# A change to a kernel

A Trainium2 kernel in raw Bass. Each change is traced through the code before it is run; then its result is given, and at the end why.

## The inputs

From the reference program:

~~~python
D_MODEL = 1024
BATCH = 1
SEQ = 1024
DEPTH = 1
CHUNK = 64
D_MIX = D_MODEL
DN_HEADS = 4
DN_HEAD_DIM = 128
DN_WIDTH = DN_HEADS * DN_HEAD_DIM
SHORT_CONV = 4
POOL_WIDTH = D_MIX - DN_WIDTH
POOL_WINDOWS = (2, 4, 8, 16)
POOL_GROUPS = len(POOL_WINDOWS)
POOL_GROUP_DIM = POOL_WIDTH // POOL_GROUPS
D_FF = ((8 * D_MODEL // 3) + 127) // 128 * 128
FFN_CONV = 3
EPS = 1e-6
IN_COLS = 4 * DN_WIDTH + 2 * DN_HEADS + POOL_WIDTH
kernel_name = 'hybrid_deltanet_multipool_convffn'
_drawn_inputs = setup_inputs
def setup_inputs(seed: int = 0) -> dict:
    key = jax.random.key(seed)
    ks = jax.random.split(key, 20)
    f32 = jnp.float32
    nrm = lambda k, shape, scale: jax.random.normal(k, shape, f32) * scale
    x = jax.random.normal(ks[0], (BATCH, SEQ, D_MODEL), f32)
    norm1_w = 1.0 + nrm(ks[1], (DEPTH, D_MODEL), 0.02)
    w_in = nrm(ks[2], (DEPTH, D_MODEL, IN_COLS), D_MODEL ** -0.5)
    conv_qkv_w = nrm(ks[3], (DEPTH, SHORT_CONV, 3 * DN_WIDTH), SHORT_CONV ** -0.5)
    a_log = jnp.log(jax.random.uniform(ks[4], (DEPTH, DN_HEADS), f32, 1.0, 16.0))
    dt = jnp.exp(jax.random.uniform(ks[5], (DEPTH, DN_HEADS), f32, math_log(1e-3), math_log(0.1)))
    dt_bias = dt + jnp.log(-jnp.expm1(-dt))
    onorm_w = 1.0 + nrm(ks[6], (DEPTH, DN_HEAD_DIM), 0.02)
    pool_w = nrm(ks[7], (DEPTH, POOL_GROUPS, POOL_GROUP_DIM, POOL_GROUP_DIM), POOL_GROUP_DIM ** -0.5)
    pool_b = nrm(ks[8], (DEPTH, POOL_GROUPS, POOL_GROUP_DIM), 0.01)
    pool_scale = 1.0 + nrm(ks[9], (DEPTH, POOL_WIDTH), 0.02)
    w_out = nrm(ks[10], (DEPTH, D_MIX, D_MODEL), D_MIX ** -0.5)
    norm2_w = 1.0 + nrm(ks[11], (DEPTH, D_MODEL), 0.02)
    w_up = nrm(ks[12], (DEPTH, D_MODEL, 2 * D_FF), D_MODEL ** -0.5)
    ffn_conv_w = nrm(ks[13], (DEPTH, FFN_CONV, 2 * D_FF), FFN_CONV ** -0.5)
    ffn_conv_b = nrm(ks[14], (DEPTH, 2 * D_FF), 0.01)
    w_down = nrm(ks[15], (DEPTH, D_FF, D_MODEL), D_FF ** -0.5)
    final_norm_w = 1.0 + nrm(ks[16], (D_MODEL,), 0.02)
    return {'x': x, 'norm1_w': norm1_w, 'w_in': w_in, 'conv_qkv_w': conv_qkv_w,
            'a_log': a_log, 'dt_bias': dt_bias, 'onorm_w': onorm_w, 'pool_w': pool_w,
            'pool_b': pool_b, 'pool_scale': pool_scale, 'w_out': w_out, 'norm2_w': norm2_w,
            'w_up': w_up, 'ffn_conv_w': ffn_conv_w, 'ffn_conv_b': ffn_conv_b,
            'w_down': w_down, 'final_norm_w': final_norm_w}
def setup_inputs(seed=0):
    import zlib
    import numpy as np
    out = dict(_drawn_inputs(seed))
    spreads = {}
    factors = {'norm1_w': 3.208,
     'onorm_w': 22.995,
     'pool_b': 8.0,
     'pool_scale': 18.905,
     'norm2_w': 13.2,
     'ffn_conv_b': 27.12,
     'final_norm_w': 8.161}
    for name, (base, spread) in spreads.items():
        noise = np.random.default_rng([zlib.crc32(name.encode()), seed]).standard_normal(out[name].shape)
        drawn = base * np.exp(spread * noise) if base else spread * noise
        out[name] = __import__('jax').numpy.asarray(drawn.astype(out[name].dtype))
    for name, factor in factors.items():
        out[name] = (out[name] * factor).astype(out[name].dtype)
    return out
~~~

## The kernel

This version passes the check below. Parts that the changes do not touch are left out, as marked.

~~~python
from contextlib import ExitStack
import concourse.bass as bass
import numpy as np
from concourse import mybir
F32 = mybir.dt.float32
F32R = mybir.dt.float32r
I32 = mybir.dt.int32
ALU = mybir.AluOpType
ACT = mybir.ActivationFunctionType
P = 128
BANK = 512
CHUNK = 64
HEADS = 4
# ... lines 14 to 16 left out
LEVELS = 5
# ... lines 18 to 22 left out
def block_program(nc, x, norm1_w, w_in, conv_qkv_w, a_log, dt_bias, onorm_w, pool_w, pool_b,
                  pool_scale, w_out, norm2_w, w_up, ffn_conv_w, ffn_conv_b, w_down, final_norm_w, out):
    SEQ, D = x.shape[1], x.shape[2]
    KT = D // P
    TT = SEQ // P
    HALF = SEQ // 2
    DN = HEADS * P
    PG = len(POOL_WINDOWS)
    FT = w_down.shape[1] // P
    FG = FT // 2
# ... lines 33 to 42 left out
    with ExitStack() as ctx:
        def sb(name, shape, dt=F32):
            return ctx.enter_context(nc.sbuf_tensor(name, shape, dt))
        def sem(name):
            return ctx.enter_context(nc.semaphore(name))
        a_hi = sb("a_hi", [P, KT, SEQ], F32R)
        with nc.sbuf_tensor("a_lo", [P, KT, SEQ], F32R) as a_lo:
# ... lines 50 to 57 left out
        B_WORDS = 18432
        with ExitStack() as early:
            early.enter_context(nc.sbuf_tensor("early_gap", [P, 6 * SEQ], F32))
            rows = early.enter_context(nc.sbuf_tensor("rows", [P, 11, P], F32))
            col_i = early.enter_context(nc.sbuf_tensor("col_i", [P, CHUNK], I32))
            row_i = early.enter_context(nc.sbuf_tensor("row_i", [P, CHUNK], I32))
            xor_i = early.enter_context(nc.sbuf_tensor("xor_i", [P, CHUNK], I32))
            shift_i = early.enter_context(nc.sbuf_tensor("shift_i", [P, 6, CHUNK], I32))
            wba = early.enter_context(nc.sbuf_tensor("wba", [P, KT, 8], F32))
            wba_hi = early.enter_context(nc.sbuf_tensor("wba_hi", [P, KT, 8], F32R))
            wba_lo = early.enter_context(nc.sbuf_tensor("wba_lo", [P, KT, 8], F32R))
            ba_T = early.enter_context(nc.sbuf_tensor("ba_T", [8, SEQ], F32))
            ba = early.enter_context(nc.sbuf_tensor("ba", [P, 8, TT], F32))
            sc = early.enter_context(nc.sbuf_tensor("sc", [P, 6, HEADS, TT], F32))
        with ExitStack() as late:
            h2_hi = late.enter_context(nc.sbuf_tensor("h2_hi", [P, KT, SEQ], F32R))
            h2_lo = late.enter_context(nc.sbuf_tensor("h2_lo", [P, KT, SEQ], F32R))
            with nc.sbuf_tensor("normed", [P, 2, D], F32) as normed:
# ... lines 76 to 78 left out
        dn_all = sb("dn_all", [P, B_WORDS])
        used = [0]
        def dn(words):
            used[0] += words
            assert used[0] <= B_WORDS
            return dn_all[:, used[0] - words:used[0]]
        raw = dn(3 * SEQ).rearrange("p (j t) -> p j t", j=3)
        qkv = dn(3 * SEQ).rearrange("p (j t) -> p j t", j=3)
        qg = dn(SEQ)
        wT = dn(SEQ)
        v_tok = dn(SEQ)
# ... lines 90 to 95 stand in the diff
        gam = dn(2 * TT * CHUNK).rearrange("p (a n) -> p a n", a=2)
        gti = dn(TT * CHUNK)
        aqkT = dn(TT * CHUNK)
        tmp = dn(TT * CHUNK)
        state = dn(P)
        v_new = dn(P)
# ... lines 102 to 109 stand in the diff
        ring_hi01 = sb("ring_hi01", [P, 2, D], F32R)
        ring_lo01 = sb("ring_lo01", [P, 2, D], F32R)
        ring_hi = [ring_hi01[:, 0, :], ring_hi01[:, 1, :], ring2_hi[:, :]]
# ... lines 113 to 118 left out
        ones = sb("ones", [P, P])
        tri = sb("tri", [P, P])
        suf = sb("suf", [P, P])
        blk_ones = sb("blk_ones", [P, P])
        half_ones = sb("half_ones", [P, 2, P])
        m_le = sb("m_le", [P, CHUNK])
        m_gt = sb("m_gt", [P, CHUNK])
# ... lines 126 to 132 stand in the diff
        inv_pos = sb("inv_pos", [P, 16])
        decay_par = sb("decay_par", [P, 3, HEADS])
        beta = sb("beta", [P, HEADS, TT])
        g_tok = sb("g_tok", [P, HEADS, TT])
        beg = sb("beg", [P, HEADS, TT])
        ex = sb("ex", [P, 4, HEADS, TT])
        stats = sb("stats", [P, 3, TT])
        bias_q = sb("bias_q", [P, 1])
        eps_b = sb("eps_b", [P, 1])
        ps = ctx.enter_context(nc.psum_tensor("ps", [P, 8 * BANK], F32))
        def bank(b, n=1):
            return ps[:, b * BANK:(b + n) * BANK]
        x_in = [sem(f"x_in{t}") for t in range(TT)]
        stage_in = [sem(f"stage_in{s}") for s in range(2)]
        names = """rows_in ba_w_in par_in pool_w_in norm_row_in out_written
            iota_done cmp_done mask_done consts_done eps_done ident_done cols_T cols_done
            sq_done ln_done rstd_done normed_done normed_T h_hi h_lo ba_w_split ba_mm ba_evac ba_T_mm ba_done
            sc_act sc_dve cum_mm ex_done
            slab_hi slab_lo dense_done dense_evac
            conv_step silu_done pooled_step
# ... lines 153 to 159 stand in the diff
            final_sq final_ln final_r final_done""".split()
        S = {n: sem(n) for n in names}
        block = ctx.enter_context(nc.Block())
        def bc(scalars, n):
            return scalars.unsqueeze(2).to_broadcast([P, scalars.shape[1], n])
        def bm(mask, n=TT):
            return mask.unsqueeze(1).to_broadcast([P, n, CHUNK])
        def b3(ap, n=CHUNK):
            return ap.rearrange("p (b n) -> p b n", n=n)
# ... lines 169 to 174 left out
        def rows_of(par):
            return slice(CHUNK * par, CHUNK * par + CHUNK)
        GROUPS = [("proj", 0, j, h) for js in ((0, 1),) for h in range(2) for j in js]
# ... lines 178 to 279 left out
        def _(pool_):
# ... lines 281 to 293 left out
            def slab_lo(n):
                pool_.wait_ge(S["slab_hi"], n + 1)
                pool_.tensor_tensor(ring_lo[n % 2], stage[:, n % 2, :], ring_hi[n % 2].bitcast(F32),
                                    ALU.subtract).then_inc(S["slab_lo"], 1)
            def right_sides(h):
                pool_.wait_ge(S["ex_done"], 1)
                if h:
                    pool_.wait_ge(S["xt_upd"], 6 * h)
# ... lines 302 to 309 left out
            pool_.wait_ge(S["consts_done"], 8)
            for h in range(HEADS):
# ... lines 312 to 314 left out
                pool_.wait_ge(S["gam_done"], h + 1)
                if h:
                    pool_.wait_ge(S["aqk_done"], h)
                pool_.tensor_tensor(b3(gti), b3(gam[:, 1, :]), bm(m_le[:, :]), ALU.mult)\
                    .then_inc(S["gti_done"], 1)
                pool_.tensor_tensor(b3(gam[:, 0, :]), b3(gam[:, 0, :]), bm(m_pair[:, :]), ALU.mult)\
                    .then_inc(S["g1_done"], 1)
# ... lines 322 to 335 stand in the diff
            def ffn_lo(n, slot, ring):
                pool_.wait_ge(S["ffn_hi"], n)
                pool_.tensor_tensor(ring_lo[ring], stage[:, slot, :], ring_hi[ring].bitcast(F32),
                                    ALU.subtract).then_inc(S["ffn_lo"], 1)
            def act_lo_of(n, e, slot):
                pool_.wait_ge(S["act_hi_done"], n)
                pool_.tensor_tensor(act_lo[:, slot, :], up_conv[:, e, 0, :],
# ... lines 343 to 347 left out
            with pool_.Fori(0, (FG - 1) // 2) as m:
                for b in range(2):
                    par = (1 + b) % 2
# ... lines 351 to 356 left out
            last = 4 + 6 * (FG - 1)
            ffn_lo(last + 1, 0, 1)
            ffn_lo(last + 2, 1, SPARE)
            act_lo_of(2 * FG, 1, 2 * ((FG - 1) % 2) + 1)
        @block.scalar
        def _(act):
            act.dma_start(norm_row[:, :], norm1_w.to_broadcast([P, D])).then_inc(S["norm_row_in"], 16)
            act.dma_start(wba[:, :, :], w_in_k[:, :, 4 * DN:4 * DN + 2 * HEADS])\
# ... lines 365 to 373 stand in the diff
                               scale=1.0 / D, bias=eps_b[:, :]).then_inc(S["ln_done"], 1)
                act.wait_ge(S["ln_done"], n + 1)
                act.activation(stats[:, 2, t:t + 1], stats[:, 1, t:t + 1], ACT.Exp, scale=-0.5)\
                    .then_inc(S["rstd_done"], 1)
            def h_hi(n, t, dst, b):
# ... lines 379 to 387 left out
            def evacuate_to(n):
                while evacuated[0] < n:
                    g = evacuated[0]
                    kind, i, j, half = GROUPS[g]
                    act.wait_ge(S["dense_done"], g + 1)
                    src = bank(g % 2)
                    gp = PG - 1 - j
                    to_cat = cat[:, 4 * half:4 * half + 4, i if kind == "proj" else HEADS + gp, :]
                    if kind == "lin":
                        act.wait_ge(S["cols_done"], 2)
# ... lines 398 to 408 stand in the diff
                            if i:
                                act.wait_ge(S["conv_step"], 12 * (i - 1) + 4 * (j + 1))
                            dst = raw[:, j, half * HALF:(half + 1) * HALF]
                        else:
# ... lines 413 to 415 left out
                            dst = raw[:, j % 2, half * HALF:(half + 1) * HALF]
                        act.activation(dst, src, ACT.Copy).then_inc(S["dense_evac"], 1)
                    evacuated[0] += 1
                    if kind == "proj" and half == 1 and 4 * i + j + 2 < N_IN:
                        slab_hi(4 * i + j + 2)
# ... lines 421 to 430 stand in the diff
                    slab_hi(0)
                elif t == 4:
                    slab_hi(1)
                elif t == 7:
# ... lines 435 to 453 left out
            def square_o(h):
                act.wait_ge(S["o_evac"], 2 * (h + 1))
                act.wait_ge(S["v_new_done"], NCH * (h + 1))
                act.activation(v_tok, o_T, ACT.Square).then_inc(S["sqo_done"], 1)
            def norm_o(h):
# ... lines 459 to 462 left out
                act.activation(v_tok, v_tok, ACT.Exp, scale=-0.5).then_inc(S["r_o"], 1)
            for i in range(HEADS + 1):
                h = i - 1
                if h >= 0:
                    for s, (step, _) in enumerate(STEPS):
                        if s >= 2:
# ... lines 469 to 479 stand in the diff
                            act.wait_ge(S["sumsq_q_mm"], h + 1)
                            act.activation(k_be, bank(4, 2), ACT.Ln, bias=eps_b[:, :])\
                                .then_inc(S["lnq"], 1)
                            act.wait_ge(S["lnq"], h + 1)
                            act.activation(k_be, k_be, ACT.Exp, scale=-0.5, bias=bias_q[:, :])\
                                .then_inc(S["rq"], 1)
                        elif step == "norm_o":
                            if h:
# ... lines 488 to 493 stand in the diff
                            act.activation(k_d, k_d, ACT.Exp, scale=-0.5).then_inc(S["rk"], 1)
                        elif step == "decay":
                            act.wait_ge(S["decay_mm"], h + 1)
                            if h:
                                act.wait_ge(S["l1_done"], h)
                            act.activation(gam[:, :, :].rearrange("p a n -> p (a n)"), bank(4, 2), ACT.Exp)\
# ... lines 500 to 506 left out
                        elif step.startswith("level") and step.endswith("a"):
                            lv = int(step[5])
                            act.wait_ge(S["t1_mm"], LEVELS * h + lv + 1)
                            act.activation(t1, bank(2), ACT.Copy).then_inc(S["t1_evac"], 1)
                        elif step == "u":
                            act.wait_ge(S["u_mm"], h + 1)
                            act.activation(v_tok, bank(2, 2), ACT.Copy).then_inc(S["u_evac"], 1)
                        elif step == "w":
                            act.wait_ge(S["w_mm"], h + 1)
                            act.activation(wT, bank(4, 2), ACT.Copy).then_inc(S["w_evac"], 1)
                        elif step.startswith("chunk") and step.endswith("b"):
                            c = int(step[5:-1])
                            if c % 8 == 7:
                                q = c // 8
                                act.wait_ge(S["o_mm"], 2 * h + q + 1)
                                act.wait_ge(S["qg_done"], h + 1)
# ... lines 523 to 601 left out
            with act.Fori(0, (FG - 1) // 2) as m:
                for b in range(2):
                    par = (1 + b) % 2
# ... lines 605 to 608 left out
                    def ups(n):
                        e, gu, half = n // 4, (n // 2) % 2, n % 2
# ... lines 611 to 629 left out
            last = 4 + 6 * (FG - 1)
# ... lines 631 to 643 left out
                    .then_inc(S["final_r"], 1)
        @block.vector
# ... lines 646 to 687 stand in the diff
                                         norm_row[:, :], ALU.mult, ALU.mult)\
                   .then_inc(S["normed_done"], 1)
            def h_lo(n, t, hi, lo, b):
                dve.wait_ge(S["h_hi"], n + 1)
                c = slice(t * P, (t + 1) * P)
                dve.tensor_tensor(lo[:, :, c], b3(bank(b, 2), P), hi[:, :, c].bitcast(F32), ALU.subtract)\
                   .then_inc(S["h_lo"], 1)
            dve.wait_ge(S["norm_row_in"], 16)
            for t in range(TT):
# ... lines 697 to 706 stand in the diff
            dve.tensor_copy(ba[:, :, :], bank(7)[:, 0:8 * TT].rearrange("p (b c) -> p c b", c=8))\
               .then_inc(S["ba_done"], 1)
            dve.wait_ge(S["ba_done"], 1)
            dve.wait_ge(S["par_in"], 32)
            dve.tensor_tensor(sc[:, 1, :, :], ba[:, HEADS:2 * HEADS, :],
                              decay_par[:, 1, :].unsqueeze(2).to_broadcast([P, HEADS, TT]), ALU.add)\
# ... lines 713 to 725 left out
            dve.reciprocal(beta[:, :, :], sc[:, 0, :, :]).then_inc(S["sc_dve"], 1)
# ... lines 727 to 731 left out
            dve.reciprocal(sc[:, 0, :, :], sc[:, 4, :, :]).then_inc(S["sc_dve"], 1)
# ... lines 733 to 745 left out
            dve.scalar_tensor_tensor(g_tok[:, :, :], sc[:, 1, :, :], -1.0,
                                     decay_par[:, 2, :].unsqueeze(2).to_broadcast([P, HEADS, TT]),
                                     ALU.mult, ALU.mult).then_inc(S["sc_dve"], 1)
# ... lines 749 to 753 left out
            dve.tensor_tensor(pool_bias[:, :], cols[:, 8, 0:PG], cols[:, 9, 0:PG], ALU.mult)\
               .then_inc(S["cols_done"], 1)
            conv_at = [0]
            def conv_op(i, seen):
                j, tap = divmod(conv_at[0] - 12 * i, 4)
                if j >= 3 or INDEX[("proj", i, j, 1)] >= seen:
# ... lines 760 to 765 stand in the diff
                else:
                    dve.wait_ge(S["conv_step"], conv_at[0])
                    dve.scalar_tensor_tensor(qkv[:, j, tap:SEQ], raw[:, j, 0:SEQ - tap], w,
                                             qkv[:, j, tap:SEQ], ALU.mult, ALU.add)\
# ... lines 770 to 788 stand in the diff
                       .then_inc(S["pooled_step"], 1)
                    pool_at[:] = [j, n + 1, done + 2]
                else:
                    w = POOL_WINDOWS[PG - 1 - j]
                    dve.scalar_tensor_tensor(src[:, 0:w - 1], src[:, 0:w - 1], float(w),
                                             inv_pos[:, 0:w - 1], ALU.mult, ALU.mult)\
                       .then_inc(S["pooled_step"], 1)
                    dve.wait_ge(S["pooled_step"], done + 1)
# ... lines 797 to 804 left out
            def norm_o(h):
                dve.wait_ge(S["r_o"], h + 1)
                dve.tensor_tensor(o_T, o_T, v_tok, ALU.mult).then_inc(S["on_done"], 1)
# ... lines 808 to 813 stand in the diff
                    if step == "norm_o" and h:
                        norm_o(h - 1)
                    elif step == "vT":
                        dve.wait_ge(S["v_T_mm"], h + 1)
# ... lines 818 to 829 left out
                    elif step == "beta_kk":
# ... lines 831 to 836 left out
                        dve.tensor_tensor(ltT, bank(5), gam[:, 1, :], ALU.mult).then_inc(S["lt_done"], 1)
                        dve.wait_ge(S["g1_done"], 2 * h + 2)
                        dve.tensor_tensor(tmp, bank(5), gam[:, 0, :], ALU.mult)\
                           .then_inc(S["l1_done"], 1)
                        dve.wait_ge(S["l1_done"], h + 1)
                        dve.tensor_tensor(b3(xinv), bm(m_eq[:, :]), b3(tmp), ALU.subtract)\
# ... lines 843 to 853 stand in the diff
                        dve.wait_ge(S["erow_done"], h + 1)
                        dve.tensor_tensor(qg.rearrange("p (b a n) -> p b a n", a=2, n=CHUNK),
                                          qkv[:, 0, :].rearrange("p (b a n) -> p b a n", a=2, n=CHUNK),
                                          o_T.rearrange("p (a b n) -> p b a n", a=2, n=CHUNK), ALU.mult)\
                           .then_inc(S["qg_done"], 1)
                    elif step == "kT":
                        dve.wait_ge(S["k_T_mm"], h + 1)
                        dve.tensor_tensor(b3(k_be, P), b3(bank(4, 2), P), bc(beg[:, h, :], P), ALU.mult)\
# ... lines 862 to 874 stand in the diff
                            dve.wait_ge(S["s_upd"], (NCH + 1) * h)
                        dve.memset(state, 0.0).then_inc(S["s_upd"], 1)
                        fill(i, groups_done(i, s - 1))
                    elif step.startswith("chunk"):
                        c = int(step[5:-1])
                        r, blk = rows_of(c % 2), c // 2
                        if step.endswith("a"):
                            dve.wait_ge(S["v_mm"], NCH * h + c + 1)
                            if c == 0:
                                dve.wait_ge(S["u_evac"], h + 1)
                            dve.tensor_tensor(v_new[r, :], v_tok[r, blk * P:(blk + 1) * P],
                                              bank(6)[r, 0:P], ALU.subtract).then_inc(S["v_new_done"], 1)
# ... lines 887 to 896 left out
            def ot_lo(t):
                dve.wait_ge(S["ot_hi"], tile_split(t))
                dve.tensor_tensor(ring_lo[t % 2], res[:, t, :], ring_hi[t % 2].bitcast(F32),
                                  ALU.subtract).then_inc(S["ot_lo"], 1)
# ... lines 901 to 1005 left out
        def _(pe):
            def transpose_tile(n, b):
# ... lines 1008 to 1010 left out
                for k in range(KT):
                    last = pe.matmul(bank(b, 2)[:, k * P:(k + 1) * P], normed[:, n % 2, k * P:(k + 1) * P],
# ... lines 1013 to 1019 left out
            def dense(n, only_pass=HEADS, until=NG):
                for _ in range(n):
# ... lines 1022 to 1024 left out
                    kind, i, j, half = GROUPS[g]
                    c = slice(half * HALF, (half + 1) * HALF)
                    if u == 0:
                        if g >= 2:
                            pe.wait_ge(S["dense_evac"], g - 1)
                        if kind == "proj":
                            pe.wait_ge(S["slab_lo"], 4 * i + j + 1)
                            if i == 0:
                                pe.wait_ge(S["h_lo"], 4 * (half + 1))
# ... lines 1034 to 1036 left out
                    if kind == "lin":
                        last = pe.matmul(bank(g % 2), pool_wt[:, PG - 1 - j, :], raw[:, j % 2, c],
                                         start=True, stop=True)
                    else:
# ... lines 1041 to 1043 left out
                        last = pe.matmul(bank(g % 2), w[slot][:, ks], a[:, k, c], start=(u == 0),
                                         stop=(u == UNITS[g] - 1))
                    at[1] += 1
                    if at[1] == UNITS[g]:
                        last.then_inc(S["dense_done"], 1)
                        at[:] = [g + 1, 0]
            def chunks(out_cols, l_of, r_of, done, banked):
                for b in range(TT):
                    for par in range(2):
                        last = pe.matmul(banked[rows_of(par), b * out_cols:(b + 1) * out_cols],
                                         l_of(par, b), r_of(par, b), start=True, stop=True)
# ... lines 1055 to 1060 stand in the diff
                for half in range(2):
                    last = pe.matmul(bank(b + half), ones[:, :], src[:, half * HALF:(half + 1) * HALF],
                                     start=True, stop=True)
                last.then_inc(S[done], 1)
# ... lines 1065 to 1068 left out
            def gates(half):
                pe.wait_ge(S["h_lo"], 4 * (half + 1))
                c = slice(half * HALF, (half + 1) * HALF)
                for k in range(KT):
                    last = three(bank(6 + half)[0:8, :], wba_hi[:, k, :], wba_lo[:, k, :],
                                 a_hi[:, k, c], a_lo[:, k, c], k == 0, k == KT - 1)
                last.then_inc(S["ba_mm"], 1)
# ... lines 1076 to 1078 left out
            pe.wait_ge(S["ba_w_split"], 2)
# ... lines 1080 to 1086 left out
            for a in range(11):
                last = pe.matmul(bank(6)[:, 44 * a:44 * (a + 1)], rows[0:44, a, :], ident[0:44, 0:44],
                                 start=True, stop=True, is_transpose=True)
            last.then_inc(S["cols_T"], 1)
            dense(24, 0)
            pe.wait_ge(S["ba_evac"], 2)
            for t in range(TT):
                last = pe.matmul(bank(7)[:, 8 * t:8 * t + 8], ba_T[:, t * P:(t + 1) * P],
                                 ident[0:8, 0:8], start=True, stop=True, is_transpose=True)
            last.then_inc(S["ba_T_mm"], 1)
# ... lines 1097 to 1099 left out
            pe.wait_ge(S["consts_done"], 8)
            gs = g_tok[:, :, :].rearrange("p h b -> p (h b)")
            for n, m in enumerate((tri[:, :], suf[:, :], half_ones[:, 0, :], half_ones[:, 1, :])):
                last = pe.matmul(bank(6)[:, n * HEADS * TT:(n + 1) * HEADS * TT], m, gs, start=True,
                                 stop=True)
            last.then_inc(S["cum_mm"], 1)
            dense(10 ** 6, 0)
            for i in range(1, HEADS + 1):
                h = i - 1
                for step, filler in STEPS:
                    if step == "start":
                        pass
                    elif step == "norm_o":
                        if h:
# ... lines 1114 to 1119 stand in the diff
                            pe.wait_ge(S["ln_o"], h)
                        pe.wait_ge(S["silu_done"], 3 * h + 3)
                        for b in range(TT):
                            last = pe.matmul(bank(6, 2)[:, b * P:(b + 1) * P], qkv[:, 2, b * P:(b + 1) * P],
                                             ident[:, :], start=True, stop=True, is_transpose=True)
# ... lines 1125 to 1131 stand in the diff
                        pe.matmul(bank(4), tri[:, :], r1, start=True, stop=True)
                        pe.matmul(bank(5), suf[:, :], r2, start=True, stop=True)\
                          .then_inc(S["decay_mm"], 1)
                    elif step == "decay_row":
                        pe.wait_ge(S["lnk"], h + 1)
                        pe.matmul(bank(2), half_ones[:, 0, :], r2, start=True, stop=True)
# ... lines 1138 to 1150 left out
                    elif step == "kT":
                        pe.wait_ge(S["l1_done"], h + 1)
                        for b in range(TT):
                            last = pe.matmul(bank(4, 2)[:, b * P:(b + 1) * P], qkv[:, 1, b * P:(b + 1) * P],
                                             ident[:, :], start=True, stop=True, is_transpose=True)
                        last.then_inc(S["k_T_mm"], 1)
                    elif step.startswith("level") and step.endswith("a"):
                        lv = int(step[5])
                        pe.wait_ge(S["bt_done"], LEVELS * h + lv + 1)
# ... lines 1160 to 1180 stand in the diff
                                last = pe.matmul(bank(4 + par)[:, b * CHUNK:(b + 1) * CHUNK],
                                                 k_be[rows_of(par), b * P:(b + 1) * P],
                                                 blk64(xinvT)(par, b), start=True, stop=True)
                        last.then_inc(S["w_mm"], 1)
                    elif step.endswith("a"):
                        c = int(step[5:-1])
                        par, b = c % 2, c // 2
                        if c == 0:
                            pe.wait_ge(S["w_evac"], h + 1)
                        if c == 0 and h:
                            pe.wait_ge(S["o_evac"], 2 * h)
# ... lines 1192 to 1197 left out
                    else:
                        c = int(step[5:-1])
                        par, b = c % 2, c // 2
# ... lines 1201 to 1205 left out
                        last = pe.matmul(o_at, v_new[r, :], aqkT[r, b * CHUNK:(b + 1) * CHUNK],
                                         start=False, stop=True)
                        if c % 8 == 7:
                            last.then_inc(S["o_mm"], 1)
# ... lines 1210 to 1248 left out
            def up_half(ring, gu, half):
                c = slice(half * HALF, (half + 1) * HALF)
                for k in range(KT):
                    ks = slice(k * P, (k + 1) * P)
                    last = three(bank(2 * gu + half), ring_hi[ring][:, ks], ring_lo[ring][:, ks],
# ... lines 1254 to 1261 left out
            def down(slabs, acts, adds, par, rings):
                pe.wait_ge(S["ffn_lo"], slabs)
                pe.wait_ge(S["act_lo_done"], acts)
                for idx in range(16):
# ... lines 1266 to 1268 left out
                    for e in range(2):
                        ring = rings[e]
                        last = three(bank(4 + idx % 4), act_hi[:, 2 * par + e, ts_],
                                     act_lo[:, 2 * par + e, ts_], ring_hi[ring][:, c],
                                     ring_lo[ring][:, c], e == 0, e == 1)
                    last.then_inc(S["res_mm"], 1)
            for gu, half in ((0, 0), (1, 0), (0, 1), (1, 1)):
                pe.wait_ge(S["ffn_lo"], gu + 1)
                pe.wait_ge(S["h_lo"], TT + 4 * (half + 1))
# ... lines 1278 to 1281 left out
            for n, evacs in ((2, (1, 3)), (3, (3, 4))):
                pe.wait_ge(S["ffn_lo"], n + 1)
                for half in range(2):
                    pe.wait_ge(S["raw_evac"], evacs[half])
# ... lines 1286 to 1292 left out
        "pool_scale", "w_out", "norm2_w", "w_up", "ffn_conv_w", "ffn_conv_b", "w_down",
        "final_norm_w"]
# ... lines 1295 to 1301 stand in the diff
        arrays[f"in_{name}"] = a
        args.append(nc.dram_tensor(f"in_{name}", a.shape, mybir.dt.from_np(a.dtype),
# ... lines 1304 to 1308 left out
~~~

## The check

Each version is built for the chip and then run in the instruction-level simulator with its race detector on. The run must end, and the outputs must be finite and agree with the reference within bounds. A version can fail by a data race, a semaphore race, a deadlock, NaN or inf, wrong values, a read of memory that it has not written, or a refusal by the build. The simulator fills memory that was never written with NaN and refuses most reads of bytes that still belong to an earlier tile.

## Change 1, to the kernel above

~~~diff
--- before.py
+++ after.py
@@ -90,6 +90,7 @@
         xinv = dn(TT * CHUNK)
         xinvT = dn(TT * CHUNK)
         t1 = dn(TT * CHUNK)
+        BT_AT = used[0]
         r1 = dn(TT * CHUNK)
         r3 = dn(TT * CHUNK)
         r2 = dn(TT * CHUNK)
@@ -102,8 +103,10 @@
         k_be = dn(SEQ)
         k_d = dn(SEQ)
         o_T = dn(SEQ)
-        bt = [r1, r3]
         ltT = r2
+        bt_x = dn_all[:, BT_AT:BT_AT + 2 * TT * CHUNK]
+        xinvT_x = qkv[:, 2, :]
+        t1_x = gam[:, :, :].rearrange("p a n -> p (a n)")
         res = sb("res", [P, TT, D])
         cat = res[:, :, :].rearrange("p t (k n) -> p t k n", n=P)
         stage = sb("stage", [P, 2, D])
@@ -126,7 +129,8 @@
         m_lt = sb("m_lt", [P, CHUNK])
         m_eq = sb("m_eq", [P, CHUNK])
         m_pair = sb("m_pair", [P, CHUNK])
-        m_level = sb("m_level", [P, 6, CHUNK])
+        m_neighbour = sb("m_neighbour", [P, CHUNK])
+        m_level = sb("m_level", [P, LEVELS, 2, CHUNK])
         cols = sb("cols", [P, 11, 44])
         pool_wt = sb("pool_wt", [P, PG, P])
         pool_bias = sb("pool_bias", [P, PG])
@@ -153,7 +157,7 @@
             rhs_done sumsq_in sumsq_q_mm sumsq_k_mm v_T_mm vb_done lnq lnk rq rk qn_done kn_done
             decay_mm gam_done decay_row_mm erow_done gti_done g1_done beta_mm kk_mm qk_mm
             gtb_done lt_done l1_done x_upd xt_upd tmpt_done aqk_done qg_done k_T_mm kbe_done kd_done
-            bt_done t1_mm t1_evac x_mm xt_mm u_mm u_evac w_mm w_evac
+            bt_done cleared t1_mm t1_evac t1_x_done xinvT_x_done x_mm xt_mm u_mm u_evac w_mm w_evac
             v_mm v_new_done s_mm s_upd o_mm o_evac sqo_done sumsq_o_mm ln_o r_o on_done head_done
             wo_hi wo_lo ot_hi ot_lo res_mm res_add
             ffn_hi ffn_lo up_mm raw_evac up_conv_step gate_silu act_done act_hi_done act_lo_done
@@ -322,14 +326,22 @@
                 pool_.wait_ge(S["g1_done"], 2 * h + 1)
                 pool_.tensor_tensor(b3(gam[:, 0, :]), b3(gam[:, 0, :]), bc(beta[:, h, :], CHUNK),
                                     ALU.mult).then_inc(S["g1_done"], 1)
+                pool_.wait_ge(S["v_T_mm"], h + 1)
+                pool_.memset(xinvT_x, 0.0).then_inc(S["cleared"], 1)
                 for lv in range(LEVELS):
                     pool_.wait_ge(S["lt_done"], h + 1)
-                    if lv >= 2:
-                        pool_.wait_ge(S["t1_mm"], LEVELS * h + lv - 1)
+                    if lv:
+                        pool_.wait_ge(S["t1_mm"], LEVELS * h + lv)
                     else:
                         pool_.wait_ge(S["beta_mm"], h + 1)
-                    pool_.tensor_tensor(b3(bt[lv % 2]), b3(ltT), bm(m_level[:, lv + 1, :]), ALU.mult)\
-                        .then_inc(S["bt_done"], 1)
+                    pool_.tensor_tensor(
+                        bt_x.rearrange("p (b a n) -> p b a n", a=2, n=CHUNK),
+                        b3(ltT).unsqueeze(2).to_broadcast([P, TT, 2, CHUNK]),
+                        m_level[:, lv, :, :].unsqueeze(1).to_broadcast([P, TT, 2, CHUNK]),
+                        ALU.mult).then_inc(S["bt_done"], 1)
+                    if lv == 0:
+                        pool_.wait_ge(S["l1_done"], h + 1)
+                        pool_.memset(t1_x, 0.0).then_inc(S["cleared"], 1)
                     if lv == 1:
                         slab_lo(4 * h + 6)
                 slab_lo(4 * h + 7)
@@ -365,9 +377,11 @@
                 .then_inc(S["ba_w_in"], 16)
             act.preload_act_table_set(LN_EXP_SET)
             def rstd(n, t):
-                if n >= 2:
+                squares = k_be
+                if n >= TT:
                     act.wait_ge(S["normed_T"], n - 1)
-                act.activation(normed[:, n % 2, :], res[:, t, :], ACT.Square,
+                    squares = normed[:, n % 2, :]
+                act.activation(squares, res[:, t, :], ACT.Square,
                                accum_out=stats[:, 0, t:t + 1]).then_inc(S["sq_done"], 1)
                 act.wait_ge(S["sq_done"], n + 1)
                 act.activation(stats[:, 1, t:t + 1], stats[:, 0, t:t + 1], ACT.Ln,
@@ -398,11 +412,12 @@
                         act.activation(to_cat, b3(src, P), ACT.Identity, scale=cols[:, 9, gp:gp + 1],
                                        bias=pool_bias[:, gp:gp + 1]).then_inc(S["dense_evac"], 1)
                     elif i < HEADS and j == 3:
+                        act.activation(to_cat, b3(src, P), ACT.Silu).then_inc(S["dense_evac"], 1)
                         if half == 0:
                             silu(i, 0)
                             silu(i, 1)
-                        act.activation(to_cat, b3(src, P), ACT.Silu).then_inc(S["dense_evac"], 1)
-                        if half == 1:
+                            squares(i)
+                        else:
                             silu(i, 2)
                     else:
                         if i < HEADS:
@@ -421,10 +436,20 @@
             def silu(i, j):
                 act.wait_ge(S["conv_step"], 12 * i + 4 * (j + 1))
                 act.activation(qkv[:, j, :], qkv[:, j, :], ACT.Silu).then_inc(S["silu_done"], 1)
+            def squares(i):
+                if i:
+                    act.wait_ge(S["w_mm"], i)
+                act.wait_ge(S["silu_done"], 3 * i + 1)
+                act.activation(k_be, qkv[:, 0, :], ACT.Square).then_inc(S["sumsq_in"], 1)
+                act.wait_ge(S["silu_done"], 3 * i + 2)
+                act.activation(t1_x, qkv[:, 1, :], ACT.Square).then_inc(S["sumsq_in"], 1)
             act.wait_ge(S["eps_done"], 2)
+            act.wait_ge(x_in[0], 16)
+            rstd(0, 0)
             for t in range(TT):
-                act.wait_ge(x_in[t], 16)
-                rstd(t, t)
+                if t + 1 < TT:
+                    act.wait_ge(x_in[t + 1], 16)
+                    rstd(t + 1, t + 1)
                 if t:
                     h_hi(t - 1, t - 1, a_hi, 2 + 2 * ((t - 1) % 2))
                 if t == 3:
@@ -469,11 +494,6 @@
                             evacuate_to(groups_done(i, s))
                         if step == "start":
                             act.preload_act_table_set(LN_EXP_SET)
-                            act.wait_ge(S["silu_done"], 3 * h + 3)
-                            if h:
-                                act.wait_ge(S["o_mm"], 2 * h)
-                            act.activation(k_be, qkv[:, 0, :], ACT.Square).then_inc(S["sumsq_in"], 1)
-                            act.activation(k_d, qkv[:, 1, :], ACT.Square).then_inc(S["sumsq_in"], 1)
                         elif step == "sumsq_q":
                             if h:
                                 square_o(h - 1)
@@ -488,6 +508,8 @@
                                 norm_o(h - 1)
                         elif step == "sumsq_k":
                             act.wait_ge(S["sumsq_k_mm"], h + 1)
+                            if h:
+                                act.wait_ge(S["o_mm"], 2 * h)
                             act.activation(k_d, bank(2, 2), ACT.Ln, bias=eps_b[:, :])\
                                 .then_inc(S["lnk"], 1)
                             act.wait_ge(S["lnk"], h + 1)
@@ -646,42 +668,6 @@
         def _(dve):
             dve.memset(eps_b[:, :], EPS).then_inc(S["eps_done"], 1)
             dve.memset(bias_q[:, :], -0.5 * float(np.log(P))).then_inc(S["eps_done"], 1)
-            dve.wait_ge(S["iota_done"], 4)
-            dve.tensor_tensor(m_le[:, :], row_i[:, :], col_i[:, :], ALU.is_le).then_inc(S["cmp_done"], 1)
-            dve.tensor_tensor(m_gt[:, :], row_i[:, :], col_i[:, :], ALU.is_gt).then_inc(S["cmp_done"], 1)
-            dve.tensor_tensor(m_lt[:, :], row_i[:, :], col_i[:, :], ALU.is_lt).then_inc(S["cmp_done"], 1)
-            dve.tensor_tensor(m_eq[:, :], row_i[:, :], col_i[:, :], ALU.is_equal)\
-               .then_inc(S["cmp_done"], 1)
-            dve.tensor_tensor(xor_i[:, :], row_i[:, :], col_i[:, :], ALU.bitwise_xor)\
-               .then_inc(S["cmp_done"], 1)
-            dve.tensor_scalar(inv_pos[:, :], col_i[:, 0:16], 1.0, None, ALU.add)\
-               .then_inc(S["cmp_done"], 1)
-            for m in (tri, suf, blk_ones, half_ones):
-                dve.memset(m[:], 0.0).then_inc(S["mask_done"], 1)
-            dve.memset(ones[:, :], 1.0).then_inc(S["mask_done"], 1)
-            dve.wait_ge(S["cmp_done"], 6)
-            for k in range(6):
-                dve.tensor_scalar(shift_i[:, k, :], xor_i[:, :], k, None, ALU.logical_shift_right)\
-                   .then_inc(S["cmp_done"], 1)
-            dve.reciprocal(inv_pos[:, :], inv_pos[:, :]).then_inc(S["cmp_done"], 1)
-            dve.wait_ge(S["cmp_done"], 13)
-            for k in range(6):
-                dve.scalar_tensor_tensor(m_level[:, k, :], shift_i[:, k, :], 1.0, m_lt[:, :],
-                                         ALU.is_equal, ALU.mult).then_inc(S["mask_done"], 1)
-            dve.scalar_tensor_tensor(m_pair[:, :], shift_i[:, 0, :], 1.0, m_gt[:, :],
-                                     ALU.is_equal, ALU.mult).then_inc(S["mask_done"], 1)
-            dve.wait_ge(S["mask_done"], 12)
-            for par in range(2):
-                r = rows_of(par)
-                dve.tensor_copy(tri[r, r], m_le[r, :]).then_inc(S["consts_done"], 1)
-                dve.tensor_copy(suf[r, r], m_gt[r, :]).then_inc(S["consts_done"], 1)
-                dve.memset(blk_ones[r, r], 1.0).then_inc(S["consts_done"], 1)
-                dve.memset(half_ones[r, par, :], 1.0).then_inc(S["consts_done"], 1)
-            dve.wait_ge(S["ba_w_in"], 16)
-            dve.tensor_copy(wba_hi[:, :, :], wba[:, :, :]).then_inc(S["ba_w_split"], 1)
-            dve.wait_ge(S["ba_w_split"], 1)
-            dve.tensor_tensor(wba_lo[:, :, :], wba[:, :, :], wba_hi[:, :, :].bitcast(F32), ALU.subtract)\
-               .then_inc(S["ba_w_split"], 1)
             def norm(n, t):
                 dve.wait_ge(S["rstd_done"], n + 1)
                 dve.scalar_tensor_tensor(normed[:, n % 2, :], res[:, t, :], stats[:, 2, t:t + 1],
@@ -697,10 +683,53 @@
                 norm(t, t)
                 if t:
                     h_lo(t - 1, t - 1, a_hi, a_lo, 2 + 2 * ((t - 1) % 2))
+                if t == 1:
+                    dve.wait_ge(S["ba_w_in"], 16)
+                    dve.tensor_copy(wba_hi[:, :, :], wba[:, :, :]).then_inc(S["ba_w_split"], 1)
+                    dve.wait_ge(S["ba_w_split"], 1)
+                    dve.tensor_tensor(wba_lo[:, :, :], wba[:, :, :], wba_hi[:, :, :].bitcast(F32), ALU.subtract)\
+                       .then_inc(S["ba_w_split"], 1)
                 if t == 6:
                     dve.wait_ge(S["ba_mm"], 1)
                     dve.tensor_copy(ba_T[:, 0:HALF], bank(6)[0:8, :]).then_inc(S["ba_evac"], 1)
             h_lo(TT - 1, TT - 1, a_hi, a_lo, 2 + 2 * ((TT - 1) % 2))
+            dve.wait_ge(S["iota_done"], 4)
+            dve.tensor_tensor(m_le[:, :], row_i[:, :], col_i[:, :], ALU.is_le).then_inc(S["cmp_done"], 1)
+            dve.tensor_tensor(m_gt[:, :], row_i[:, :], col_i[:, :], ALU.is_gt).then_inc(S["cmp_done"], 1)
+            dve.tensor_tensor(m_lt[:, :], row_i[:, :], col_i[:, :], ALU.is_lt).then_inc(S["cmp_done"], 1)
+            dve.tensor_tensor(m_eq[:, :], row_i[:, :], col_i[:, :], ALU.is_equal)\
+               .then_inc(S["cmp_done"], 1)
+            dve.tensor_tensor(xor_i[:, :], row_i[:, :], col_i[:, :], ALU.bitwise_xor)\
+               .then_inc(S["cmp_done"], 1)
+            dve.tensor_scalar(inv_pos[:, :], col_i[:, 0:16], 1.0, None, ALU.add)\
+               .then_inc(S["cmp_done"], 1)
+            for m in (tri, suf, blk_ones, half_ones, m_level):
+                dve.memset(m[:], 0.0).then_inc(S["mask_done"], 1)
+            dve.memset(ones[:, :], 1.0).then_inc(S["mask_done"], 1)
+            dve.wait_ge(S["cmp_done"], 6)
+            for k in range(6):
+                dve.tensor_scalar(shift_i[:, k, :], xor_i[:, :], k, None, ALU.logical_shift_right)\
+                   .then_inc(S["cmp_done"], 1)
+            dve.reciprocal(inv_pos[:, :], inv_pos[:, :]).then_inc(S["cmp_done"], 1)
+            dve.wait_ge(S["cmp_done"], 13)
+            dve.wait_ge(S["mask_done"], 6)
+            dve.scalar_tensor_tensor(m_neighbour[:, :], shift_i[:, 0, :], 1.0, m_lt[:, :],
+                                     ALU.is_equal, ALU.mult).then_inc(S["mask_done"], 1)
+            for lv in range(LEVELS):
+                for par in range(2):
+                    r = rows_of(par)
+                    dve.scalar_tensor_tensor(m_level[r, lv, par, :], shift_i[r, lv + 1, :], 1.0,
+                                             m_lt[r, :], ALU.is_equal, ALU.mult)\
+                       .then_inc(S["mask_done"], 1)
+            dve.scalar_tensor_tensor(m_pair[:, :], shift_i[:, 0, :], 1.0, m_gt[:, :],
+                                     ALU.is_equal, ALU.mult).then_inc(S["mask_done"], 1)
+            dve.wait_ge(S["mask_done"], 18)
+            for par in range(2):
+                r = rows_of(par)
+                dve.tensor_copy(tri[r, r], m_le[r, :]).then_inc(S["consts_done"], 1)
+                dve.tensor_copy(suf[r, r], m_gt[r, :]).then_inc(S["consts_done"], 1)
+                dve.memset(blk_ones[r, r], 1.0).then_inc(S["consts_done"], 1)
+                dve.memset(half_ones[r, par, :], 1.0).then_inc(S["consts_done"], 1)
             dve.wait_ge(S["ba_mm"], 2)
             dve.tensor_copy(ba_T[:, HALF:SEQ], bank(7)[0:8, :]).then_inc(S["ba_evac"], 1)
             dve.wait_ge(S["ba_T_mm"], 1)
@@ -760,6 +789,8 @@
                     return
                 w = cols[:, 4 + (3 - tap), j * HEADS + i:j * HEADS + i + 1]
                 if tap == 0:
+                    if i and j == 2:
+                        dve.wait_ge(S["u_mm"], i)
                     dve.wait_ge(S["dense_evac"], INDEX[("proj", i, j, 1)] + 1)
                     dve.tensor_scalar(qkv[:, j, :], raw[:, j, :], w, None, ALU.mult)\
                        .then_inc(S["conv_step"], 1)
@@ -770,19 +801,21 @@
                        .then_inc(S["conv_step"], 1)
                 conv_at[0] += 1
             pool_at = [0, 0, 0]
-            gam_flat = gam[:, :, :].rearrange("p a n -> p (a n)")
+            q_buf = qkv[:, 0, :]
             def pool_op(seen):
                 j, n, done = pool_at
                 if j >= PG or INDEX[("proj", HEADS, j, 1)] >= seen:
                     return
                 u = raw[:, j % 2, :]
-                src = u if n == 0 else (raw[:, 2, :], gam_flat)[(n - 1) % 2]
-                dst = (raw[:, 2, :], gam_flat)[n % 2]
+                src = u if n == 0 else (raw[:, 2, :], q_buf)[(n - 1) % 2]
+                dst = (raw[:, 2, :], q_buf)[n % 2]
                 lag = 1 << n
                 if n == 0:
                     dve.wait_ge(S["dense_evac"], INDEX[("proj", HEADS, j, 1)] + 1)
                 if done:
                     dve.wait_ge(S["pooled_step"], done)
+                else:
+                    dve.wait_ge(S["qg_done"], HEADS)
                 if n <= PG - 1 - j:
                     dve.tensor_copy(dst[:, 0:lag], src[:, 0:lag]).then_inc(S["pooled_step"], 1)
                     dve.tensor_tensor(dst[:, lag:SEQ], src[:, lag:SEQ], src[:, 0:SEQ - lag], ALU.add)\
@@ -808,6 +841,11 @@
                 dve.wait_ge(S["on_done"], h + 1)
                 dve.scalar_tensor_tensor(cat[:, :, h, :], b3(o_T, P), cols[:, 10, 0:1], cat[:, :, h, :],
                                          ALU.mult, ALU.mult).then_inc(S["head_done"], 1)
+            def block_diagonal(dst, src, done):
+                for par in range(2):
+                    r = rows_of(par)
+                    dve.tensor_copy(dst.rearrange("p (b a n) -> p b a n", a=2, n=CHUNK)[r, :, par, :],
+                                    b3(src)[r]).then_inc(S[done], 1)
             for i in range(HEADS + 1):
                 h = i - 1
                 for s, (step, _) in enumerate(STEPS if h >= 0 else ()):
@@ -843,11 +881,14 @@
                            .then_inc(S["x_upd"], 1)
                         dve.wait_ge(S["lt_done"], h + 1)
                         dve.wait_ge(S["x_upd"], LEVELS * h + 1)
-                        dve.tensor_tensor(b3(tmp), b3(ltT), bm(m_level[:, 0, :]), ALU.mult)\
+                        dve.tensor_tensor(b3(tmp), b3(ltT), bm(m_neighbour[:, :]), ALU.mult)\
                            .then_inc(S["tmpt_done"], 1)
                         dve.wait_ge(S["tmpt_done"], h + 1)
                         dve.tensor_tensor(b3(xinvT), bm(m_eq[:, :]), b3(tmp), ALU.subtract)\
                            .then_inc(S["xt_upd"], 1)
+                        dve.wait_ge(S["xt_upd"], (LEVELS + 1) * h + 1)
+                        dve.wait_ge(S["cleared"], 2 * h + 1)
+                        block_diagonal(xinvT_x, xinvT, "xinvT_x_done")
                     elif step == "qk":
                         dve.wait_ge(S["qk_mm"], h + 1)
                         dve.tensor_tensor(aqkT, bank(2), gti, ALU.mult).then_inc(S["aqk_done"], 1)
@@ -862,13 +903,20 @@
                            .then_inc(S["kbe_done"], 1)
                         dve.tensor_tensor(b3(k_d, P), b3(bank(4, 2), P), bc(ex[:, 1, h, :], P), ALU.mult)\
                            .then_inc(S["kd_done"], 1)
-                    elif step.startswith("level") and step.endswith("b"):
+                    elif step.startswith("level") and step.endswith("a"):
+                        lv = int(step[5])
+                        dve.wait_ge(S["t1_evac"], LEVELS * h + lv + 1)
+                        dve.wait_ge(S["cleared"], 2 * h + 2)
+                        block_diagonal(t1_x, t1, "t1_x_done")
+                    elif step.startswith("level"):
                         lv = int(step[5])
                         if lv < LEVELS - 1:
                             dve.wait_ge(S["x_mm"], (LEVELS - 1) * h + lv + 1)
                             dve.tensor_tensor(xinv, xinv, bank(3), ALU.subtract).then_inc(S["x_upd"], 1)
                         dve.wait_ge(S["xt_mm"], LEVELS * h + lv + 1)
                         dve.tensor_tensor(xinvT, xinvT, bank(4), ALU.subtract).then_inc(S["xt_upd"], 1)
+                        dve.wait_ge(S["xt_upd"], (LEVELS + 1) * h + lv + 2)
+                        block_diagonal(xinvT_x, xinvT, "xinvT_x_done")
                         fill(i, groups_done(i, s - 1))
                     elif step == "w":
                         if h:
@@ -1055,6 +1103,11 @@
                 last.then_inc(S[done], 1)
             def blk64(ap):
                 return lambda par, b: ap[rows_of(par), b * CHUNK:(b + 1) * CHUNK]
+            def blocks(cols, l_x, r_of, done, banked):
+                for b in range(TT):
+                    last = pe.matmul(banked[:, b * cols:(b + 1) * cols], l_x[:, b * P:(b + 1) * P],
+                                     r_of[:, b * cols:(b + 1) * cols], start=True, stop=True)
+                last.then_inc(S[done], 1)
             def tok64(ap):
                 return lambda par, b: ap[:, b * P + par * CHUNK:b * P + (par + 1) * CHUNK]
             def sum_of_squares(b, src, done):
@@ -1114,6 +1167,8 @@
                             norm_o(h - 1)
                     elif step == "sumsq_q":
                         pe.wait_ge(S["sumsq_in"], 2 * h + 1)
+                        if h:
+                            pe.wait_ge(S["o_evac"], 2 * h)
                         sum_of_squares(4, k_be, "sumsq_q_mm")
                     elif step == "vT":
                         if h:
@@ -1125,7 +1180,7 @@
                         last.then_inc(S["v_T_mm"], 1)
                     elif step == "sumsq_k":
                         pe.wait_ge(S["sumsq_in"], 2 * h + 2)
-                        sum_of_squares(2, k_d, "sumsq_k_mm")
+                        sum_of_squares(2, t1_x, "sumsq_k_mm")
                     elif step == "decay":
                         pe.wait_ge(S["rhs_done"], 3 * h + 2)
                         pe.wait_ge(S["lnq"], h + 1)
@@ -1160,21 +1215,21 @@
                         pe.wait_ge(S["x_upd"], LEVELS * h + lv + 1)
                         if lv == 0:
                             pe.wait_ge(S["aqk_done"], h + 1)
-                        chunks(CHUNK, blk64(bt[lv % 2]), blk64(xinv), "t1_mm", bank(2))
+                        blocks(CHUNK, bt_x, xinv, "t1_mm", bank(2))
                     elif step.startswith("level"):
                         lv = int(step[5])
                         pe.wait_ge(S["t1_evac"], LEVELS * h + lv + 1)
-                        pe.wait_ge(S["xt_upd"], (LEVELS + 1) * h + lv + 1)
+                        pe.wait_ge(S["xinvT_x_done"], 2 * ((LEVELS + 1) * h + lv + 1))
                         if lv == 0:
                             pe.wait_ge(S["kd_done"], h + 1)
                         if lv < LEVELS - 1:
-                            chunks(CHUNK, blk64(xinvT), blk64(t1), "x_mm", bank(3))
-                        chunks(CHUNK, blk64(t1), blk64(xinvT), "xt_mm", bank(4))
+                            blocks(CHUNK, xinvT_x, t1, "x_mm", bank(3))
+                        pe.wait_ge(S["t1_x_done"], 2 * (LEVELS * h + lv + 1))
+                        blocks(CHUNK, t1_x, xinvT, "xt_mm", bank(4))
                     elif step == "u":
-                        pe.wait_ge(S["xt_upd"], (LEVELS + 1) * (h + 1))
+                        pe.wait_ge(S["xinvT_x_done"], 2 * (LEVELS + 1) * (h + 1))
                         pe.wait_ge(S["vb_done"], h + 1)
-                        chunks(P, blk64(xinvT), lambda par, b: v_tok[rows_of(par), b * P:(b + 1) * P],
-                               "u_mm", bank(2, 2))
+                        blocks(P, xinvT_x, v_tok, "u_mm", bank(2, 2))
                     elif step == "w":
                         for b in range(TT):
                             for par in range(2):
@@ -1295,7 +1350,8 @@
 def kernel(**inputs):
     import concourse.bacc as bacc
     from concourse.bass_utils import run_bass_kernel_spmd
-    nc = bacc.Bacc("TRN2", target_bir_lowering=False, num_devices=1)
+    nc = bacc.Bacc("TRN2", target_bir_lowering=False, num_devices=1,
+                   dynamic_dma_scratch_size=1024)
     arrays, args = {}, []
     for name in _INS:
         a = np.ascontiguousarray(inputs[name])
~~~

### Trace

1. Hunks in order.
- dn layout: `BT_AT` marks the first word of r1; `bt_x` covers r1 and r3, `xinvT_x` is `qkv[:, 2, :]`, `t1_x` is all of `gam`.
- Masks: `m_neighbour` is added and `m_level` becomes [P,5,2,64].
- Semaphores: `cleared`, `t1_x_done`, `xinvT_x_done`.
- Pool: two memsets per head; one wide `bt_x` product per level.
- ACT: `rstd` squares into `k_be` for n < 8; the j == 3 evacuation comes first; `squares(i)` replaces the "start" squares; `rstd` runs a tile ahead; `lnk` gains an `o_mm` wait.
- DVE: constants move after the norm loop, the wba split moves to t == 1, `conv_op` gains a `u_mm` wait, `pool_op` uses q instead of gam, and `block_diagonal` is added.
- PE: `blocks` with 128-row stationaries, an `o_evac` wait, and sumsq_k reading `t1_x`.
- Build: DMA scratch 1024.

2. Word offsets in dn_all. raw 0–3072, qkv to 6144, qg to 7168, wT to 8192, v_tok to 9216, xinv to 9728, xinvT to 10240, t1 to 10752, r1 to 11264, r3 to 11776, r2 to 12288, gam to 13312, gti/aqkT/tmp to 14848, state and v_new to 15104, k_be to 16128, k_d to 17152, o_T to 18176. `bt_x` is 10752–11776, exactly r1+r3. The early tensors occupy 6144–9600 and normed, behind two 8192-word tensors, 16384–18432, if all three stacks open at one address. On that layout `k_be` meets neither, so early squares are harmless there.

3. Does dropping the `normed_T` wait let norm(n) overwrite a slot still being transposed? `norm` itself waits only for `rstd_done`. Take norm(2), slot 0, last read by transpose 0. DVE's iteration t=1 ran h_lo(0), with `dve.wait_ge(S["h_hi"], n + 1)`. That reads the transposed bank, as does h_hi, whose body is not printed. norm(7) likewise follows h_lo(5). Each new slot write follows evacuation of its old occupant's transpose. For n = 8 the old wait returns, with value 7, which is transpose 6, slot 0. Successive `k_be` squares are separated by `act.wait_ge(S["sq_done"], n + 1)`.

4. Moved constants: mask_done increments are five memsets + ones = 6, neighbour 7, ten level pieces 17, pair 18; waits 6 and 18 agree. cmp_done is 6 + 7 = 13. consts_done remains 8. col_i through shift_i lie at 7552–8128, in qg and wT, first written in head steps after PE and Pool have waited for consts_done. inv_pos and ones are used only there too. ident's making (lines 281 to 293) is left out, so whether it needs cmp_done cannot be read.

5. Can the later wba split stall PE? The split now follows h_lo(0), which needs transpose 0. PE has `pe.wait_ge(S["ba_w_split"], 2)` after three unprinted lines. If tile 0 is transposed in them, no cycle exists; gates(0) itself needs `h_lo` 4. Those lines are left out, so this remains open, with no printed line showing a cycle.

6. bt_x: level 0 waits `beta_mm` h+1 and `lt_done` h+1, as both old halves did. Level 1 waits t1_mm 5h+1, incremented by level 0's `blocks`; level 4 waits 5h+4. One buffer therefore suffices. For the next head `right_sides` waits xt_upd 6h, beyond all t1 matmuls. The operand shapes are [P,8,2,64] on both sides, and the mask is zero where par differs from the partition half, because the memset precedes half-only writes.

7. Zeroing: `xinvT_x` is cleared after `v_T_mm` h+1, when the transposes have read v. `cleared` = 2h+1 releases DVE's first diagonal. `t1_x` is cleared after `l1_done` h+1; on DVE l1 follows lt and the wait for `g1_done` 2h+2, which covers both gam halves' Pool products. `cleared` = 2h+2 releases level0a. Both increments come from one Pool stream, so no reordering meets either value early.

8. Levels, h=0. Initial: xt_upd 1, xinvT_x_done 2. level0b on PE waits 2·1. `x_mm` reads `xinvT_x` and t1; `xt_mm` waits t1_x_done 2. DVE waits `xt_mm` 1 before rewriting xinvT, then xt_upd 2, then copies; xinvT_x_done 4. At lv 4 the wait is 10, after which the copies make 12, exactly u's `2 * (LEVELS + 1)`. For h=2 lv=3: PE waits 2·16 = 32, produced by 24 + 8. `t1_x` for lv+1 is rewritten after DVE has seen xt_mm lv. t1 itself: ACT's next evacuation needs t1_mm, PE needs x_upd, and DVE's copies precede that x_upd in its FIFO.

9. Arithmetic of `blocks`: out rows a·64+m sum only over half a, because the stationary is block diagonal, each matmul equal to two matmuls of chunks. Columns are 8·64 = 512, one bank; u is 8·128 over banks 2–3, 128 per matmul. Every matmul starts its own columns and none accumulates, so the Trainium skill's PSUM page, where a start flag clears only bits over the bank, gives no damage.

10. squares(i): `k_be` was read by w, and `w_mm` i covers head i-1; PE order puts the last xt_mm, reading `t1_x`, before it. It reads q and k after silu_done 3i+1 and 3i+2; later normalisation depends on sumsq. sumsq_q overwrites banks 4–5: w_evac was already awaited at chunk 0, and the added `o_evac` 2h covers o. Banks 2–3: u_evac precedes w_evac on ACT's FIFO. `k_d` is now first written by lnk, behind o_mm 2h and sumsq_k_mm. The decay write into gam waits `decay_mm`, and PE reads `t1_x` before that in the printed step order.

11. Can the new waits deadlock? `conv_op` with j == 2 waits u_mm i on DVE, which also supplies the levels u needs; ACT's `w_mm` wait sits in evacuations while ACT supplies t1_evac. Both are safe only if groups j = 2 half 1 and j = 3 half 0 are reached late enough. STEPS and the filler counts are left out. Only order can be said: the (2, half 1) group is gated by `>= seen`. This remains the main uncertainty.

12. Pooling in `qkv[:, 0, :]`: the first op waits qg_done 4; DVE has passed `qk_mm` by the printed fill points in the levels, so PE's q reads are over. Lin reads only raw. conv for i = 4 does not exist.

13. Space: m_level grows 384 to 640 words and m_neighbour adds 64, 1280 bytes, while scratch is cut. The total cannot be formed. The SBUF page says the scratch holds SWDGE descriptor rings; no printed Pool line issues a DMA.

14. Weighing: no printed line gives a fault. The riskiest new access is DVE's conv write to `qkv[:, 2, :]`, aliasing `xinvT_x`; `dve.wait_ge(S["u_mm"], i)` closes its race, with only unseen step placement able to turn it into a stall. A pass is forecast, with deadlock the runner-up.

Verdict before the run: it passes the check (chance of passing: 77 in 100).

### Result

The version passed the check.

## Why change 1 passed

A near version failed with a data race:

~~~text
PsumBankConflict: PSUM bank conflict (core 0): Activation READ(ps) and the earlier PE WRITE(ps) both use PSUM bank 5, partitions 0-31, and nothing orders them: the earlier instruction is PE instruction #781 and engine Activation is only synchronized with PE instructions through #767.
Prior Instruction I-3988 :  PE Matmult out=[dt.float32@ps_set+2560:[[4096, 128], [1, 512]]] in=[dt.float32@dn_all_set+15616:[[18432, 128], [1, 512]], dt.float32@ones_set:[[128, 128], [1, 128]]] start_tensor_calc=True stop_tensor_calc=True tile_size=(128, 128) tile_position=(0, 0)  update:S[sumsq_q_mm]++1
[cut]
~~~

From that version to this one:

~~~diff
--- before.py
+++ after.py
@@ -1168,4 +1168,6 @@
                     elif step == "sumsq_q":
                         pe.wait_ge(S["sumsq_in"], 2 * h + 1)
+                        if h:
+                            pe.wait_ge(S["o_evac"], 2 * h)
                         sum_of_squares(4, k_be, "sumsq_q_mm")
                     elif step == "vT":
~~~

It holds because PE does not overwrite banks 4 and 5 for the next head's `sumsq_q` until ACT has copied out the previous head's outputs: `pe.wait_ge(S["o_evac"], 2 * h)`.

Before the change, `k_be` was squared in ACT's "start" step. ACT is a strict FIFO (PSUM page), so `sumsq_in` came after the previous head's output copies and protected the banks as a side effect. The change moves the square into `squares(i)`, called while evacuating head i's projections, during head i-1's steps. Its only wait on head i-1 is `w_mm` i, so `sumsq_in` can be met while those outputs are still in PSUM.

The near version lacks only the `o_evac` wait. Its message names I-3988: input at word 15616 (`k_be` at 15104 plus 512), output at word 2560, the start of bank 5, updating `sumsq_q_mm`. ACT's read of bank 5 was ordered with PE only through #767, not #781. The message does not print that ACT instruction; it is likely the output copy at the end of the previous head, whose body is left out.

The rule comes from the message and the PSUM page: two engines on one bank and quadrant must be ordered; accesses that collide there mean, on the chip, an error and mostly wrong data. Not run on a chip.

The trace in hindsight. The forecast was right. Step 10 decided it: "the added `o_evac` 2h covers o" is the line the near version lacks, though the step does not say that moving the squares made it necessary, and step 14 ranked DVE's conv write behind the `u_mm` wait as riskiest instead.

Step 4 is false in "in qg and wT": `col_i` to `shift_i` occupy words 7552–8128, and `wT` spans 7168–8192, so only `wT` is met.

Step 10's "printed step order" and its placing of `xt_mm` and `u_evac` rest on STEPS, which is left out. Steps 3, 5, 11 and 13 also lean on unprinted lines. The pass settles, for the simulator, the stall doubts of steps 5 and 11 and the space doubt of step 13.

To carry over. When a producer is moved earlier on its engine, list what its semaphore used to imply through that engine's FIFO, such as finished PSUM evacuations, and check that the consumer's waits still cover each.
